# Reordered weight splits in the attention loop, and a re-pipelined pool-mix and branch-projection phase ahead of the gated merge

A Trainium2 kernel in raw Bass, reviewed for correctness before it was run.

## The reference

~~~python
import jax, jax.numpy as jnp
from jax import lax
import numpy as np
D_MODEL = 1024
BATCH = 1
SEQ = 1024
DEPTH = 1
POOL_WINDOWS = (2, 4, 8, 16)
POOL_GROUPS = len(POOL_WINDOWS)
POOL_WIDTH = D_MODEL // 2
POOL_GROUP_DIM = POOL_WIDTH // POOL_GROUPS
HEAD_DIM = 64
ATTN_WIDTH = D_MODEL // 2
N_HEADS = ATTN_WIDTH // HEAD_DIM
Q_BLOCK = 128
N_BRANCHES = 2
D_FF = ((8 * D_MODEL + 3 * 256 - 1) // (3 * 256)) * 256
RMS_EPS = 1e-6
IN_SPLITS = (POOL_WIDTH, ATTN_WIDTH, ATTN_WIDTH, ATTN_WIDTH, N_HEADS, D_MODEL, D_MODEL)
IN_WIDTH = sum(IN_SPLITS)
kernel_name = "hybrid_pool_fox_gated_block"
def rmsnorm(x, g):
    xf = x.astype(jnp.float32)
    r = lax.rsqrt(jnp.mean(xf * xf, axis=-1, keepdims=True) + RMS_EPS)
    return (xf * r).astype(x.dtype) * g
def causal_multiscale_pool(u):
    B, S, _ = u.shape
    ug = u.reshape(B, S, POOL_GROUPS, POOL_GROUP_DIM)
    c = jnp.cumsum(ug.astype(jnp.float32), axis=1)
    t = jnp.arange(S)
    outs = []
    for g, w in enumerate(POOL_WINDOWS):
        cg = c[:, :, g]
        c_prev = jnp.pad(cg, ((0, 0), (w, 0), (0, 0)))[:, :S]
        cnt = jnp.minimum(t + 1, w).astype(jnp.float32)[None, :, None]
        outs.append((cg - c_prev) / cnt)
    mean = jnp.stack(outs, axis=2)
    return (mean - ug.astype(jnp.float32)).astype(u.dtype)
def forgetting_attention(q, k, v, log_f):
    B, S, H, Dh = q.shape
    q = q.transpose(0, 2, 1, 3)
    k = k.transpose(0, 2, 1, 3)
    v = v.transpose(0, 2, 1, 3)
    F = jnp.cumsum(log_f, axis=1).transpose(0, 2, 1)
    scale = HEAD_DIM ** -0.5
    outs = []
    for i in range(S // Q_BLOCK):
        lo, hi = i * Q_BLOCK, (i + 1) * Q_BLOCK
        s = jnp.einsum('bhqd,bhkd->bhqk', q[:, :, lo:hi], k[:, :, :hi]).astype(jnp.float32) * scale
        s = s + F[:, :, lo:hi, None] - F[:, :, None, :hi]
        mask = (lo + jnp.arange(Q_BLOCK))[:, None] >= jnp.arange(hi)[None, :]
        s = jnp.where(mask, s, -jnp.inf)
        p = jax.nn.softmax(s, axis=-1).astype(v.dtype)
        outs.append(jnp.einsum('bhqk,bhkd->bhqd', p, v[:, :, :hi]))
    o = jnp.concatenate(outs, axis=2)
    return o.transpose(0, 2, 1, 3).reshape(B, S, H * Dh)
def setup_inputs(seed: int = 0) -> dict:
    key = jax.random.key(seed)
    ks = jax.random.split(key, 16)
    f32 = jnp.float32
    n = lambda k, shape, fan_in: jax.random.normal(k, shape, f32) * (fan_in ** -0.5)
    return {
        "x": jax.random.normal(ks[0], (BATCH, SEQ, D_MODEL), f32),
        "norm1_g": 1.0 + 0.02 * jax.random.normal(ks[1], (DEPTH, D_MODEL), f32),
        "w_in": n(ks[2], (DEPTH, D_MODEL, IN_WIDTH), D_MODEL),
        "b_forget": 2.0 + 0.5 * jax.random.normal(ks[3], (DEPTH, N_HEADS), f32),
        "pool_mix": n(ks[4], (DEPTH, POOL_GROUPS, POOL_GROUP_DIM, POOL_GROUP_DIM), POOL_GROUP_DIM),
        "pool_scale": 1.0 + 0.1 * jax.random.normal(ks[5], (DEPTH, POOL_WIDTH), f32),
        "w_pool_out": n(ks[6], (DEPTH, POOL_WIDTH, D_MODEL), POOL_WIDTH),
        "w_attn_out": n(ks[7], (DEPTH, ATTN_WIDTH, D_MODEL), ATTN_WIDTH),
        "w_out": n(ks[8], (DEPTH, D_MODEL, D_MODEL), D_MODEL),
        "norm2_g": 1.0 + 0.02 * jax.random.normal(ks[9], (DEPTH, D_MODEL), f32),
        "w_ffn_gate": n(ks[10], (DEPTH, D_MODEL, D_FF), D_MODEL),
        "w_ffn_up": n(ks[11], (DEPTH, D_MODEL, D_FF), D_MODEL),
        "w_ffn_down": n(ks[12], (DEPTH, D_FF, D_MODEL), D_FF),
        "norm_f_g": 1.0 + 0.02 * jax.random.normal(ks[13], (D_MODEL,), f32),
    }
def reference(x, norm1_g, w_in, b_forget, pool_mix, pool_scale, w_pool_out, w_attn_out, w_out,
              norm2_g, w_ffn_gate, w_ffn_up, w_ffn_down, norm_f_g):
    B, S, _ = x.shape
    offs = np.cumsum((0,) + IN_SPLITS)
    for l in range(DEPTH):
        h = rmsnorm(x, norm1_g[l])
        z = h @ w_in[l]
        u, q, k, v, fl, gp, ga = [z[..., int(offs[i]):int(offs[i + 1])] for i in range(len(IN_SPLITS))]
        p = causal_multiscale_pool(u)
        p = jnp.einsum('bsgc,gcd->bsgd', p, pool_mix[l]).reshape(B, S, POOL_WIDTH) * pool_scale[l]
        pool_y = p @ w_pool_out[l]
        log_f = jax.nn.log_sigmoid(fl.astype(jnp.float32) + b_forget[l].astype(jnp.float32))
        a = forgetting_attention(q.reshape(B, S, N_HEADS, HEAD_DIM), k.reshape(B, S, N_HEADS, HEAD_DIM),
                                 v.reshape(B, S, N_HEADS, HEAD_DIM), log_f)
        attn_y = a @ w_attn_out[l]
        merged = jax.nn.sigmoid(gp) * pool_y + jax.nn.sigmoid(ga) * attn_y
        x = x + merged @ w_out[l]
        h2 = rmsnorm(x, norm2_g[l])
        x = x + (jax.nn.silu(h2 @ w_ffn_gate[l]) * (h2 @ w_ffn_up[l])) @ w_ffn_down[l]
    return rmsnorm(x, norm_f_g)
_drawn_inputs = setup_inputs
def setup_inputs(seed=0):
    import zlib
    import numpy as np
    out = dict(_drawn_inputs(seed))
    spreads = {}
    factors = {'norm1_g': 4.346, 'norm2_g': 4.239, 'norm_f_g': 2.742}
    for name, (base, spread) in spreads.items():
        noise = np.random.default_rng([zlib.crc32(name.encode()), seed]).standard_normal(out[name].shape)
        drawn = base * np.exp(spread * noise) if base else spread * noise
        out[name] = __import__('jax').numpy.asarray(drawn.astype(out[name].dtype))
    for name, factor in factors.items():
        out[name] = (out[name] * factor).astype(out[name].dtype)
    return out
~~~

## The kernel before

This version passed the check below.

Parts that the change does not touch are left out, as marked.

~~~python
import concourse.bass as bass
from concourse import mybir
from contextlib import ExitStack
P = 128
S = 1024
D = 1024
NT = S // P
KD = D // P
HALF = 512
BW = 512
NH = 8
DH = 64
NG = 4
DFF = 2816
KF = DFF // P
EPS = 1e-6
NEG = -1.0e30
COL_U, COL_Q, COL_K, COL_V = 0, BW, 2 * BW, 3 * BW
COL_F = 4 * BW
COL_GP = COL_F + NH
COL_GA = COL_GP + D
VF = BW + NH
VH = VF // 2
C_U3 = 14
C_GATE = C_U3 + 1
C_OUT = C_GATE + 3 * KD
C_FFN = C_OUT + 2 * KD
C_DOWN = C_FFN + 2 * KF
C_END = C_DOWN + 2 * KF
ROUNDS = [1 if (s % 8) < 4 else 2 for s in range(16)]
RSUM = [0]
for _s in range(32):
    RSUM.append(RSUM[-1] + ROUNDS[_s % 16])
RPAIR = RSUM[16]
FILL = {1: (0, 0, 8), 2: (0, 8, 16), 3: (0, 16, 24), 4: (1, 0, 12), 5: (1, 12, 24),
        6: (2, 0, 8), 7: (2, 8, 16), 8: (2, 16, 24), 9: (3, 0, 12), 10: (3, 12, 24),
        11: (4, 0, 12), 12: (4, 12, 24), 13: (5, 0, 8), 14: (5, 8, 16), 15: (5, 16, 24)}
FILL_LAST = {3: (4, 0, 6), 4: (4, 6, 12), 5: (4, 12, 18), 6: (4, 18, 24),
             11: (5, 0, 6), 12: (5, 6, 12), 13: (5, 12, 18), 14: (5, 18, 24)}
AHEAD = 3
# ... lines 41 to 47 left out
def hybrid_block(nc, x, norm1_g, w_in, b_forget, pool_mix, pool_scale, w_pool_out, w_attn_out,
                 w_out, norm2_g, w_gate, w_up, w_down, norm_f_g, out):
    f32, f32r = mybir.dt.float32, mybir.dt.float32r
    ACT, ALU, AX = mybir.ActivationFunctionType, mybir.AluOpType, mybir.AxisListType
# ... lines 52 to 62 left out
    frow_q = nc.dram_tensor("frow_q", (NH, 4, S), f32, kind="Internal").ap()
    frow_k = nc.dram_tensor("frow_k", (NH, 4, S), f32, kind="Internal").ap()
    at_d = nc.dram_tensor("at_d", (NH, DH, S), f32, kind="Internal").ap()
    at_rows = at_d.rearrange("h d t -> (h d) t")
    u_d = nc.dram_tensor("u_d", (NG, P, S), f32, kind="Internal").ap()
    x2_d = nc.dram_tensor("x2_d", (NT, P, D), f32, kind="Internal").ap()
    ctx = ExitStack()
    with ctx:
        base = -(-nc.sbuf_base // 32) * 32
        slab_words = (nc.sbuf_usable_end - base) // 4 // 8 * 8 - 16
        ctx.enter_context(nc.sbuf_tensor("slab", [P, slab_words], f32))
# ... lines 74 to 186 left out
        ps = ctx.enter_context(nc.psum_tensor("ps", [P, 8, HALF], f32))
        ps_flat = ps[:].rearrange("p b n -> p (b n)")
        def sem(name):
            return ctx.enter_context(nc.semaphore(name))
# ... lines 191 to 242 left out
        def _(sp):
            def load_chunk(c, dc, src0, src1):
                wait(sp, s_wlo, c - 1 + dc)
                sp.dma_start(w_raw[c % 2][:, 0:512], src0).then_inc(s_wraw[c % 2], 16)
                sp.dma_start(w_raw[c % 2][:, 512:1024], src1).then_inc(s_wraw[c % 2], 16)
            def load_cols(c, dc, w, col):
                wait(sp, s_wlo, c - 1 + dc)
                for j in range(2):
                    sp.dma_start(w_raw[c % 2][:, 512 * j:512 * j + 512].rearrange("p (k m) -> p k m", m=P),
                                 w[:, 4 * j:4 * j + 4, bass.ds(col, P)]).then_inc(s_wraw[c % 2], 16)
            def load_half(c, w, col, k0):
                wait(sp, s_wlo, c - 1)
                for j in range(2):
                    sp.dma_start(w_raw[c % 2][:, 256 * j:256 * j + 256].rearrange("p (k m) -> p k m", m=P),
                                 w[:, k0 + 2 * j:k0 + 2 * j + 2, col:col + P]).then_inc(s_wraw[c % 2], 16)
            def load_x(j, u):
                wait(sp, s_xn, 2 * j + u - 1)
# ... lines 260 to 287 left out
            def store_at(p, g4):
                wait(sp, s_pvev, 4 * p + g4 + 1)
                sp.dma_start(at_d[2 * p + g4 // 2, :, HALF * (g4 % 2):HALF * (g4 % 2) + HALF],
                             at_st[g4 % 2][:]).then_inc(s_atst[g4 % 2], 16)
            wait(sp, s_z, 4)
            load_frows(0, 0)
            def load_branches(c, dc, col):
                wait(sp, s_wlo, c - 1 + dc)
                for i, w in enumerate((wpool_d, wattn_d)):
                    sp.dma_start(w_raw[c % 2][:, 512 * i:512 * i + 512].rearrange("p (k m) -> p k m", m=P),
# ... lines 298 to 322 left out
            wait(sp, s_atst[1], 16 * 8)
            wait(sp, s_pvev, 16)
            sp.dma_start(mix_raw[:], mix_d).then_inc(s_mixw, 16)
            for g in range(NG):
# ... lines 327 to 331 left out
            for n in range(1, 3):
                sp.dma_start(u_sb[n % 2][:], u_d[NG - 1 - n]).then_inc(s_uld[n % 2], 16)
            for n in range(2, 4):
                wait(sp, s_alo, n - 1)
# ... lines 336 to 350 left out
            for n in range(2 * KD):
# ... lines 352 to 356 left out
                if n == 3:
                    wait(sp, s_py, 2 * KD)
                    wait(sp, s_ay, 2 * KD)
                if 3 <= n < 3 + NT:
                    sp.dma_start(x2[:, n - 3, :], x_d[n - 3]).then_inc(s_xr[(n - 3) // 4], 16)
# ... lines 362 to 385 left out
        def _(pool):
            g = nc.gpsimd
            def w_low(c, dc=0, width=1024):
                end = c in (C_FFN - 1, C_END - 1)
                hi, lo = (w_end_hi, w_end_lo) if end else (w_hi[c % 2], w_lo[c % 2])
                wait(pool, s_whi, c + 1 + dc)
                g.tensor_tensor(lo[:, 0:width], w_raw[c % 2][:, 0:width], hi[:, 0:width].bitcast(f32),
                                ALU.subtract).then_inc(s_wlo, 1)
            def inv_root(n, col):
                wait(pool, s_var, n + 1)
                g.tensor_tensor(rstd[:, bass.ds(col, 1)], var[:, bass.ds(col, 1)], neg_half[:],
                                ALU.pow).then_inc(s_rstd, 1)
            g.memset(neg_half[:], -0.5).then_inc(s_cid, 1)
            g.memset(ident[:], 0.0).then_inc(s_cid, 1)
            pool.wait_ge(s_cid, 2)
            g.affine_select(out=ident[:], in_=ident[:], compare_op=ALU.not_equal, fill=1.0, base=0,
                            pattern=[[-1, P]], channel_multiplier=1).then_inc(s_const, 1)
# ... lines 403 to 407 left out
            g.memset(f_one[:], 1.0).then_inc(s_const, 1)
            pool.wait_ge(s_cid, 4)
            g.affine_select(out=mask_f[:], in_=mask_f[:], compare_op=ALU.is_ge, fill=NEG, base=0,
                            pattern=[[-1, P]], channel_multiplier=1).then_inc(s_const, 1)
# ... lines 412 to 420 left out
            def stack_low(p, e):
                r = slice(DH * e, DH * e + DH)
                wait(pool, s_std, 3 * (2 * p + e) + 3)
                wait(pool, s_z, 4)
                if not isinstance(p, int) or 2 * p + e > 1:
                    wait(pool, s_s, 16 * p + (0 if e else -8))
                g.tensor_tensor(k2[e][r, :], k_raw[r, :], k1[e][r, :].bitcast(f32),
                                ALU.subtract).then_inc(s_stp, 1)
                wait(pool, s_stp, 2 * p + e + 1)
            def v_low(p, e):
                wait(pool, s_vshi, 2 * p + e + 1)
                g.tensor_tensor(vs[e][:, :, DH:2 * DH], v_raw[:, :, bass.ds((2 * p + e) * DH, DH)],
                                vs[e][:, :, 0:DH].bitcast(f32), ALU.subtract).then_inc(s_vslo, 1)
            wait(pool, s_v, NT)
            wait(pool, s_wlo, 2)
            for e in range(2):
                r = slice(DH * (1 - e), DH * (1 - e) + DH)
                g.memset(q2[e][r, :].bitcast(f32), 0.0).then_inc(s_z, 1)
                g.memset(k2[e][r, :].bitcast(f32), 0.0).then_inc(s_z, 1)
                wait(pool, s_z, 2 * e + 2)
            v_low(0, 0)
            w_low(2)
            w_low(3)
            stack_low(0, 0)
            def attention(p, last):
                stack_low(p, 1)
                v_low(p, 1)
                if not last:
                    w_low(4, 4 * p, 512)
                    stack_low(p + 1, 0)
                    w_low(5, 4 * p, 512)
                    v_low(p + 1, 0)
                    w_low(6, 4 * p)
                    w_low(7, 4 * p)
                    wait(pool, s_wlo, 4 * p + 8)
                else:
                    w_low(C_GATE + 1)
            attention(0, False)
            with pool.Fori(1, 3) as p:
                attention(p, False)
            attention(3, True)
            wait(pool, s_mixhi, 1)
            g.tensor_tensor(mix_lo[:], mix_raw[:], mix_hi[:].bitcast(f32), ALU.subtract).then_inc(s_mixlo, 1)
            def a_low(n):
                wait(pool, s_ahi, n + 1)
                g.tensor_tensor(a_lo[:, n, :], a_raw[n % 2][:], a_hi[:, n, :].bitcast(f32),
                                ALU.subtract).then_inc(s_alo, 1)
            for n in range(NG):
                a_low(n)
                if n == 1:
                    w_low(C_GATE + 2)
            for i in range(1, 6):
                w_low(C_GATE + 2 + i)
            with pool.Fori(1, KD // 2) as j:
                for i in range(6):
                    w_low(C_GATE + 2 + i, 6 * j)
# ... lines 477 to 503 left out
        def _(act):
            a = nc.scalar
            def w_high(c, dc=0, width=1024):
                wait(act, s_wraw[c % 2], 32 * (c // 2 + 1) + 16 * dc)
                hi = w_end_hi if c in (C_FFN - 1, C_END - 1) else w_hi[c % 2]
                a.activation(hi[:, 0:width], w_raw[c % 2][:, 0:width], ACT.Copy).then_inc(s_whi, 1)
            def square(j, u):
                wait(act, s_x[u], 16 * (j + 1))
# ... lines 512 to 553 left out
            a.activation(fl[:], fe[:], ACT.Ln, bias=1.0).then_inc(s_fa, 1)
            def evac_qk(p, n, bank):
                wait(act, s_pj, qk_units(p, n))
                dst = (q_raw, k_raw)[n // 2]
# ... lines 558 to 599 left out
            def evac_pv(p, g4):
                wait(act, s_pv, 4 * p + g4 + 1)
                wait(act, s_pvev, 4 * p + g4)
                a.activation(pv_tmp[:], ps[DH:2 * DH, 6, :], ACT.Copy).then_inc(s_pvt, 1)
            def f_high(b):
# ... lines 605 to 620 left out
            evac_qk(0, 3, 4)
            w_high(3)
            softmax_exp(0, 0)
            p_high(0, 0)
            softmax_exp(0, 1)
            act.wait_ge(s_fst, 64)
            def attention(p, last):
                for s in range(16):
                    if s == 0:
                        stack_high(p, 1)
                    if s < 15 or not last:
                        p_high(p, s + 1)
                    if s < 14 or not last:
                        softmax_exp(p, s + 2)
                    unit, _, until = (FILL_LAST if last else FILL).get(s, (0, 0, 0))
                    unit = unit if until == 24 else None
                    if unit == 0:
                        wait(act, s_std, 3 * (2 * p + 2))
                        wait(act, s_stp, 2 * p + 2)
                    if unit in (0, 1, 2, 3):
                        evac_qk(p + 1, unit, 7)
                    elif unit is not None:
                        evac_u(p, unit - 4, last)
                    evac_t(p, s)
                    if s in (4, 8, 12):
                        evac_pv(p, s // 4 - 1)
                    if s == 1:
                        v_high(p, 1)
                    if last:
                        if unit == 5:
                            w_high(C_GATE + 1)
                        continue
                    if unit in (1, 3):
                        w_high(4 + unit // 2, 4 * p, 512)
                    if unit == 5:
                        w_high(6, 4 * p)
                        w_high(7, 4 * p)
                    if s == 7:
                        stack_high(p + 1, 0)
                    if s == 12:
                        v_high(p + 1, 0)
                evac_pv(p, 3)
            attention(0, False)
            with act.Fori(1, 3) as p:
                attention(p, False)
            attention(3, True)
            act.wait_ge(s_mixw, 16 * (1 + NG))
            a.activation(mix_hi[:], mix_raw[:], ACT.Copy).then_inc(s_mixhi, 1)
            def a_high(n):
                wait(act, s_araw[n % 2], 16 * (n // 2 + 1))
                a.activation(a_hi[:, n, :], a_raw[n % 2][:], ACT.Copy).then_inc(s_ahi, 1)
            def pool_high(n):
                wait(act, s_pool, n + 1)
                wait(act, s_mix, 2 * (n - 1))
                a.activation(pool_hi[n % 2][:], pool[:], ACT.Copy).then_inc(s_plh, 1)
            def pp_high(n):
                g = NG - 1 - n
                for b in range(2):
                    wait(act, s_mix, 2 * n + b + 1)
                    a.activation(pp_hi[:, g, HALF * b:HALF * b + HALF], ps[:, 4 + 2 * (n % 2) + b, :], ACT.Copy,
                                 scale=pscale[:, g:g + 1]).then_inc(s_pph, 1)
            def sigmoids(m, i):
                s_in, s_done, dst, bank = ((s_gp, s_sgp, sig_p, 0), (s_ga, s_sga, sig_a, 2))[i]
                for b in range(2):
                    wait(act, s_in, 2 * m + b + 1)
                    if b == 0:
                        wait(act, s_mrg, m)
                    a.activation(dst[:, HALF * b:HALF * b + HALF], ps[:, bank + b, :],
                                 ACT.Sigmoid).then_inc(s_done, 1)
            def gates(j, u):
                m, c = 2 * j + u, C_GATE + 3 * u
                for i in range(2):
                    sigmoids(m, i)
                    w_high(c + 2 + i, 6 * j)
                wait(act, s_ay, 2 * m + 2)
                w_high(c + 4, 6 * j)
            a_high(0)
            a_high(1)
            pool_high(0)
            sigmoids(0, 0)
            w_high(C_GATE + 2)
            pp_high(0)
            pool_high(1)
            a_high(2)
            a_high(3)
            sigmoids(0, 1)
            w_high(C_GATE + 3)
            for n in (1, 2):
                pp_high(n)
                pool_high(n + 1)
            pp_high(3)
            wait(act, s_ay, 2)
            w_high(C_GATE + 4)
            gates(0, 1)
            with act.Fori(1, KD // 2) as j:
                for u in range(2):
                    gates(j, u)
            def left_high(n, src, k, hh, dst):
                a.activation(dst[n % 2][:], src[:, k, HALF * hh:HALF * hh + HALF] if isinstance(k, int)
                             else src[:, bass.ds(k, 1), HALF * hh:HALF * hh + HALF].rearrange("p o n -> p (o n)"),
                             ACT.Copy).then_inc(s_lhi, 1)
            def norm_square(n, src, junk):
                wait(act, s_sq, n)
                a.activation(junk[:], src, ACT.Square, accum_out=ssq[:, n:n + 1]).then_inc(s_sq, 1)
            act.wait_ge(s_mrg, 2)
            left_high(0, merged, 0, 0, le_hi)
            left_high(1, merged, 1, 0, le_hi)
            for n in range(2 * KD - 2):
                if n == KD - 1:
                    wait(act, s_tile, 4)
                else:
                    wait(act, s_kused, n + 1 - n // KD)
                wait(act, s_mrg, min(n + 3, KD))
                left_high(n + 2, merged, (n + 2) % KD, (n + 2) // KD, le_hi)
                if n < 2 * KD - 3:
                    w_high(C_OUT + 2 + n)
                if n == 2 * KD - 4:
                    w_high(C_FFN - 1)
# ... lines 739 to 816 left out
        def _(dve):
            v = nc.vector
            def variance(n):
                wait(dve, s_sq, n + 1)
                v.tensor_scalar(var[:, bass.ds(n, 1)], ssq[:, bass.ds(n, 1)], 1.0 / D, EPS,
                                ALU.mult, ALU.add).then_inc(s_var, 1)
            def normalise(n, dst, src, done):
                wait(dve, s_rstd, n + 1)
                v.scalar_tensor_tensor(dst, src, rstd[:, bass.ds(n, 1)], gain[:],
                                       ALU.mult, ALU.mult).then_inc(done, 1)
            def norm_x(j, u):
                variance(2 * j + u)
                wait(dve, s_tp, 2 * (2 * j + u - 1))
                normalise(2 * j + u, xn[u][:], xt[u][:], s_xn)
            def low_h(j, u):
                t = 2 * j + u
                wait(dve, s_v, t - 1)
                for b in range(2):
                    wait(dve, s_hshi, 2 * t + b + 1)
                    wait(dve, s_hthi, 2 * t + b + 1)
                    v.tensor_tensor(hs_lo[u][:, 4 * b:4 * b + 4, :],
                                    ps[:, 2 * u + b, :].rearrange("p (k n) -> p k n", n=P),
                                    hs_hi[u][:, 4 * b:4 * b + 4, :].bitcast(f32),
                                    ALU.subtract).then_inc(s_hslo, 1)
                wait(dve, s_hslo, 2 * t + 2)
                v.tensor_copy(h_lo[:, :, bass.ds(t * P, P)], hs_lo[u][:].bitcast(f32)).then_inc(s_htlo, 1)
# ... lines 843 to 852 left out
            for i in range(4):
# ... lines 854 to 856 left out
                v.tensor_tensor(wv_lo[:, 2 * i:2 * i + 2, :], wv_raw[:, 2 * i:2 * i + 2, :],
                                wv_hi[:, 2 * i:2 * i + 2, :].bitcast(f32), ALU.subtract).then_inc(s_wvlo, 1)
            def stage_a(j):
                norm_x(j + 1, 0)
# ... lines 861 to 882 left out
            dve.wait_ge(s_fa, 2)
            v.scalar_tensor_tensor(fe[:], fz[:], 0.0, fl[:], ALU.min, ALU.subtract).then_inc(s_fz, 1)
            dve.wait_ge(s_fcum, 1)
            v.tensor_copy(fa[:], ps[:, 0, 0:NT * NH].rearrange("p (t h) -> p t h", h=NH)).then_inc(s_fz, 1)
            for b in range(2):
                dve.wait_ge(s_fhi, 2 * b + 2)
                dst = f_hi[:, 1, HALF * b:HALF * b + HALF]
                v.tensor_tensor(dst.bitcast(f32r), ps[0:NH, 1 + b, :], f_hi[:, 0, HALF * b:HALF * b + HALF],
                                ALU.subtract).then_inc(s_flo, 1)
                dve.wait_ge(s_flo, 2 * b + 1)
                v.tensor_scalar(f_neg[:, 1, HALF * b:HALF * b + HALF], dst, -1.0, None,
                                ALU.mult).then_inc(s_flo, 1)
            def stack_q(p, e):
# ... lines 896 to 900 left out
                v.tensor_tensor(q1[e][o, :], q_raw[r, :], q2[e][r, :].bitcast(f32),
                                ALU.subtract).then_inc(s_std, 1)
            def stack_k(p, e):
                r = slice(DH * e, DH * e + DH)
# ... lines 905 to 918 left out
            def p_low(p, s):
# ... lines 920 to 923 left out
                v.scalar_tensor_tensor(p_lo[s % 2][:, 0:n], p_raw[s % 2][:, 0:n], rowinv[s % 2][:],
                                       p_hi[s % 2][:, 0:n].bitcast(f32), ALU.mult,
                                       ALU.subtract).then_inc(s_plo, 1)
            def evac_t(p, s):
                i = s % 8
# ... lines 929 to 935 left out
            def evac_pv(p, g4):
                wait(dve, s_pvt, 4 * p + g4 + 1)
                wait(dve, s_atst[g4 % 2], 16 * (2 * p + g4 // 2))
                v.tensor_tensor(at_st[g4 % 2][:], ps[0:DH, 6, :], pv_tmp[:], ALU.add).then_inc(s_pvev, 1)
            dve.wait_ge(s_z, 4)
            stack_q(0, 0)
# ... lines 942 to 949 left out
            def attention(p, last):
                for s in range(16):
# ... lines 952 to 961 left out
                    if s in (4, 8, 12):
                        evac_pv(p, s // 4 - 1)
                    if s == 8 and not last:
                        stack_q(p + 1, 0)
                    if s == 10 and not last:
                        stack_k(p + 1, 0)
                evac_pv(p, 3)
            attention(0, False)
            with dve.Fori(1, 3) as p:
                attention(p, False)
            attention(3, True)
            link = [0]
            def chain(ins):
                link[0] += 1
                ins.then_inc(s_dve, 1)
                dve.wait_ge(s_dve, link[0])
            def pp_low(n):
                g = NG - 1 - n
                for b in range(2):
                    wait(dve, s_pph, 2 * n + b + 1)
                    v.scalar_tensor_tensor(pp_lo[:, g, HALF * b:HALF * b + HALF],
                                           ps[:, 4 + 2 * (n % 2) + b, :], pscale[:, g:g + 1],
                                           pp_hi[:, g, HALF * b:HALF * b + HALF].bitcast(f32),
                                           ALU.mult, ALU.subtract).then_inc(s_ppl, 1)
            for n in range(NG):
                g = NG - 1 - n
                w = 2 << g
                if n == 0:
                    wait(dve, s_pjev, fill_units(3, 6, True))
                else:
                    wait(dve, s_uld[n % 2], 16 * ((n + 1) // 2))
                u = u_sb[n % 2] if n else u_st
                cur = u
                for i in range(g + 1):
                    d = 1 << i
                    nxt = win[i % 2]
                    v.tensor_copy(nxt[:, 0:d], cur[:, 0:d])
                    chain(v.tensor_tensor(nxt[:, d:S], cur[:, d:S], cur[:, 0:S - d], ALU.add))
                    cur = nxt
                wait(dve, s_plh, n)
                wait(dve, s_pll, n)
                v.tensor_tensor(head_tmp[:, 0:w], cur[:, 0:w], inv_cnt[:, 0:w], ALU.mult)
                chain(v.scalar_tensor_tensor(pool[:, w:S], cur[:, w:S], 1.0 / w, u[:, w:S],
                                             ALU.mult, ALU.subtract))
                v.tensor_tensor(pool[:, 0:w], head_tmp[:, 0:w], u[:, 0:w], ALU.subtract).then_inc(s_pool, 1)
                wait(dve, s_plh, n + 1)
                wait(dve, s_mix, 2 * (n - 1))
                v.tensor_tensor(pool_lo[n % 2][:], pool[:], pool_hi[n % 2][:].bitcast(f32),
                                ALU.subtract).then_inc(s_pll, 1)
                if n:
                    pp_low(n - 1)
            pp_low(NG - 1)
            def merge(j):
                for u in range(2):
                    m = 2 * j + u
                    for s_in, s_gate, sig, bank in ((s_py, s_sgp, sig_p, 4), (s_ay, s_sga, sig_a, 6)):
                        for b in range(2):
                            wait(dve, s_gate, 2 * m + b + 1)
                            wait(dve, s_in, 2 * m + b + 1)
                            h = slice(HALF * b, HALF * b + HALF)
                            v.tensor_tensor(sig[:, h], ps[:, bank + b, :], sig[:, h], ALU.mult).then_inc(s_mul, 1)
                    wait(dve, s_mul, 4 * m + 4)
                    v.tensor_tensor(merged[:, bass.ds(m, 1), :],
                                    sig_p[:].rearrange("p (o n) -> p o n", o=1),
                                    sig_a[:].rearrange("p (o n) -> p o n", o=1), ALU.add).then_inc(s_mrg, 1)
            merge(0)
            with dve.Fori(1, KD // 2) as j:
                merge(j)
            def left_low(n, src, k, hh, hi, lo):
                s_ap = (src[:, k, HALF * hh:HALF * hh + HALF] if isinstance(k, int)
                        else src[:, bass.ds(k, 1), HALF * hh:HALF * hh + HALF].rearrange("p o n -> p (o n)"))
                v.tensor_tensor(lo[n % 2][:], s_ap, hi[n % 2][:].bitcast(f32), ALU.subtract).then_inc(s_llo, 1)
            def add_tile(t, n, dst):
                wait(dve, s_tile, n + 1)
# ... lines 1036 to 1038 left out
            def h2_low(t):
                for b in range(2):
                    wait(dve, s_h2hi, 2 * t + b + 1)
                    hd = h_hi[:, 4 * b:4 * b + 4, t * P:t * P + P]
                    v.tensor_tensor(h_lo[:, 4 * b:4 * b + 4, t * P:t * P + P],
                                    ps[:, 2 * (t if t < 4 else t % 2) + b, :].rearrange("p (k n) -> p k n", n=P),
                                    hd.bitcast(f32), ALU.subtract).then_inc(s_h2lo, 1)
            def norm2(t):
                normalise(KD + t, xn2[:, t, :], x2[:, t, :], s_xn2)
# ... lines 1048 to 1128 left out
        def _(pe):
            mm = nc.tensor.matmul
            def group(bank, stats, movs, first=True, last=True):
                n = len(stats)
                for i in range(n):
                    ins = mm(bank, stats[i], movs[i], start=first and i == 0, stop=last and i == n - 1)
                return ins
            def three(wh, wl, hh, hl):
                return wh + wh + wl, hh + hl + hh
            def w_tiles(c, k0, n):
                cut = lambda t: [t[c % 2][:, P * k:P * k + P] for k in range(k0, k0 + n)]
                return cut(w_hi), cut(w_lo)
            def cols(hi, lo, b, n, k0=0):
                cut = lambda t: [t[:, k, HALF * b:HALF * b + HALF] for k in range(k0, k0 + n)]
                return cut(hi), cut(lo)
            def column_product(c, b, bank):
                return group(ps[:, bank, :], *three(*w_tiles(c, 0, KD), *cols(h_hi, h_lo, b, KD)))
            def transpose_x(j, u):
# ... lines 1147 to 1186 left out
            for n in range(4):
                if n % 2 == 0:
                    wait(pe, s_wlo, 1 + n // 2)
                column_product(n // 2, n % 2, 7 - n).then_inc(s_pj, 1)
                if n == 0:
# ... lines 1192 to 1225 left out
            def transposes(p, s, r):
                i = s % 8
                n = min(4, i + 1 - 4 * r)
                for src, ready, free, done, bank in ((p_hi, s_phi, s_evh, s_th, 4), (p_lo, s_plo, s_evl, s_tl, 5)):
# ... lines 1230 to 1232 left out
                    for k in range(n):
                        ins = nc.tensor.transpose(ps[:, bank, P * k:P * k + P].bitcast(f32r),
                                                  src[s % 2][:, (4 * r + k) * P:(4 * r + k + 1) * P], ident_r[:])
                    ins.then_inc(done, 1)
            def values(p, s):
                e, g = s // 8, (s % 8) // 4
                wait(pe, s_vslo, 2 * p + e + 1)
                wait(pe, s_evh, RPAIR * p + RSUM[s + 1])
                wait(pe, s_evl, RPAIR * p + RSUM[s + 1])
                wait(pe, s_pvev, 4 * p + s // 4)
                nk = 4 * g + 4
                for x_, pt in enumerate((pt_hi, pt_lo)):
                    for k in range(nk):
                        q0 = max(0, k - 4 * g) * P
                        ins = mm(ps[:, 6, q0:HALF], vs[e][:, k, :], pt[:, k, q0:HALF],
                                 start=(x_ == 0 and k == 0), stop=(x_ == 1 and k == nk - 1))
                ins.then_inc(s_pv, 1)
            def fill(p, s, last):
                n, a, b = (FILL_LAST if last else FILL)[s]
                if a == 0:
                    wait(pe, s_pjev, fill_units(p, n, last))
                    if n % 2 == 0:
                        wait(pe, s_wlo, C_U3 + 1 if last else 4 * p + (3, 4, 6)[n // 2])
                if n < 4 or last:
                    st, mv = three(*w_tiles(n // 2 % 2, 0, KD), *cols(h_hi, h_lo, n % 2, KD))
                else:
                    st, mv = [], []
                    for k0 in range(0, KD, 4):
                        part = three(*w_tiles(k0 // 4, 0, 4), *cols(h_hi, h_lo, n % 2, 4, k0))
                        st, mv = st + part[0], mv + part[1]
                ins = group(ps[:, 7, :], st[a:b], mv[a:b], first=(a == 0), last=(b == 3 * KD))
                if b == 3 * KD:
                    ins.then_inc(s_pj, 1)
            pe.wait_ge(s_cid, 6)
            pe.wait_ge(s_flo, 4)
            pe.wait_ge(s_fhi, 4)
            for s in range(AHEAD):
                scores(0, s)
            def attention(p, last):
                for s in range(16):
                    if s in (FILL_LAST if last else FILL):
                        fill(p, s, last)
                    transposes(p, s, 0)
                    if s + AHEAD < 16 or not last:
                        scores(p, s + AHEAD)
                    if ROUNDS[s] == 2:
                        transposes(p, s, 1)
                    if s % 4 == 3:
                        values(p, s)
            attention(0, False)
            with pe.Fori(1, 3) as p:
                attention(p, False)
            attention(3, True)
            def mix(n):
                g = NG - 1 - n
                wait(pe, s_mixlo, 1)
                wait(pe, s_plh, n + 1)
                wait(pe, s_pll, n + 1)
                wait(pe, s_pph, 2 * (n - 1))
                wait(pe, s_ppl, 2 * (n - 1))
                for b in range(2):
                    h = slice(HALF * b, HALF * b + HALF)
                    w, l = mix_hi[:, g, :], mix_lo[:, g, :]
                    hi, lo = pool_hi[n % 2][:, h], pool_lo[n % 2][:, h]
                    group(ps[:, 4 + 2 * (n % 2) + b, :], [w, w, l], [hi, lo, hi]).then_inc(s_mix, 1)
            pe.wait_ge(s_exp, 64)
            pe.wait_ge(s_evh, 4 * RPAIR)
            pe.wait_ge(s_evl, 4 * RPAIR)
            pe.wait_ge(s_pvev, 16)
            def gated(j):
                for u in range(2):
                    m, c = 2 * j + u, C_GATE + 3 * u
                    for i, (done, free, bank) in enumerate(((s_gp, s_sgp, 0), (s_ga, s_sga, 2))):
                        wait(pe, s_wlo, c + i + 1 + 6 * j)
                        wait(pe, free, 2 * m)
                        for b in range(2):
                            column_product(c + i, b, bank + b).then_inc(done, 1)
                        if i == 0 and isinstance(m, int) and m == 0:
                            mix(0)
                    wait(pe, s_wlo, c + 3 + 6 * j)
                    wait(pe, s_mrg, m)
                    if isinstance(m, int) and m == 0:
                        for n in range(1, NG):
                            mix(n)
                        pe.wait_ge(s_ppl, 2 * NG)
                        pe.wait_ge(s_pph, 2 * NG)
                        pe.wait_ge(s_alo, NG)
                    for hi, lo, k0, done, bank in ((pp_hi, pp_lo, 0, s_py, 4), (a_hi, a_lo, 4, s_ay, 6)):
                        for b in range(2):
                            group(ps[:, bank + b, :],
                                  *three(*w_tiles(c + 2, k0, 4), *cols(hi, lo, b, 4))).then_inc(done, 1)
            gated(0)
            with pe.Fori(1, KD // 2) as j:
                gated(j)
            def row_tile(t, n, c, lhi, llo, first, last):
                cut = slice(P * t, P * t + P)
                hi, lo = lhi[n % 2][:, cut], llo[n % 2][:, cut]
                whi, wlo = (w_end_hi, w_end_lo) if c in (C_FFN - 1, C_END - 1) else (w_hi[c % 2], w_lo[c % 2])
                for i, (l, w) in enumerate(((hi, whi), (hi, wlo), (lo, whi))):
                    for f in range(2):
                        ins = mm(ps[:, 2 * t + f, :], l, w[:, HALF * f:HALF * f + HALF],
                                 start=first and i == 0, stop=last and i == 2)
                return ins
            def row_step(n, c, lhi, llo, first, last, free=None):
                for t in range(4):
                    if free is not None:
                        free(t)
                    ins = row_tile(t, n, c, lhi, llo, first, last)
                    if last:
                        ins.then_inc(s_tile, 1)
                if not last:
                    ins.then_inc(s_kused, 1)
            def row_end(n, c, lhi, llo, l0=0):
                pe.wait_ge(s_wlo, c + 1)
                pe.wait_ge(s_llo, l0 + n + 1)
                for t in range(4):
                    row_tile(t, n, c, lhi, llo, False, False)
                    if t == 0:
                        pe.wait_ge(s_wlo, c + 2)
                        pe.wait_ge(s_llo, l0 + n + 2)
                    row_tile(t, n + 1, c + 1, lhi, llo, False, True).then_inc(s_tile, 1)
# ... lines 1354 to 1358 left out
            for n in range(2 * KD - 2):
                pe.wait_ge(s_wlo, C_OUT + n + 1)
                pe.wait_ge(s_llo, n + 1)
                row_step(n, C_OUT + n, le_hi, le_lo, n % KD == 0, n % KD == KD - 1,
# ... lines 1363 to 1379 left out
            def ffn(m, dm):
                for i, done in enumerate((s_fg, s_fu)):
                    wait(pe, s_wlo, C_FFN + 2 * m + i + 1 + 2 * dm)
                    wait(pe, s_silu if i == 0 else s_prod, 2 * m + 2 * dm - 2)
                    for b in range(2):
                        column_product(C_FFN + i, b, 4 - 4 * (m % 2) + 2 * i + b).then_inc(done, 1)
            for b in range(2):
                pe.wait_ge(s_h2lo, NT * (b + 1))
                pe.wait_ge(s_h2hi, NT * (b + 1))
                for i, done in enumerate((s_fg, s_fu)):
                    wait(pe, s_wlo, C_FFN + i + 1)
                    column_product(C_FFN + i, b, 4 + 2 * i + b).then_inc(done, 1)
                    if b == 0 and i == 0:
                        for t in range(6, 8):
# ... lines 1394 to 1400 left out
            def down(n, dn, first=False, last=False, free=None):
                wait(pe, s_wlo, C_DOWN + n + 1 + dn)
                wait(pe, s_llo, l0 + n + 1 + dn)
                row_step(n, C_DOWN + n, lg_hi, lg_lo, first, last, free)
# ... lines 1405 to 1415 left out
_INS = ["x", "norm1_g", "w_in", "b_forget", "pool_mix", "pool_scale", "w_pool_out", "w_attn_out",
        "w_out", "norm2_g", "w_ffn_gate", "w_ffn_up", "w_ffn_down", "norm_f_g"]
def kernel(**inputs):
# ... lines 1419 to 1423 left out
    for name in _INS:
        a = np.ascontiguousarray(inputs[name])
        arrays[f"in_{name}"] = a
        args.append(nc.dram_tensor(f"in_{name}", a.shape, mybir.dt.from_np(a.dtype), kind="ExternalInput").ap())
    out = nc.dram_tensor("out_0", (1, S, D), mybir.dt.float32, kind="ExternalOutput").ap()
# ... lines 1429 to 1432 left out
~~~

## The change

The change shortens stalls around the hand-over from attention to the gated merge. In the attention loop, chunk 5 of the weights is split into its high and low parts earlier, and the fill matmuls wait for each half of the U weights only when they need it. After attention, the pooling chain on VectorE runs one window ahead of its low-part and projection work. For the first merge tile the attention projection is issued before the pool projection, so TensorE has work while the last mixed pool groups are still being evacuated.

~~~diff
--- before.py
+++ after.py
@@ -446,10 +446,10 @@
                 stack_low(p, 1)
                 v_low(p, 1)
                 if not last:
                     w_low(4, 4 * p, 512)
+                    w_low(5, 4 * p, 512)
                     stack_low(p + 1, 0)
-                    w_low(5, 4 * p, 512)
                     v_low(p + 1, 0)
                     w_low(6, 4 * p)
                     w_low(7, 4 * p)
                     wait(pool, s_wlo, 4 * p + 8)
@@ -640,8 +640,10 @@
                     if unit in (0, 1, 2, 3):
                         evac_qk(p + 1, unit, 7)
                     elif unit is not None:
                         evac_u(p, unit - 4, last)
+                    if unit == 3:
+                        w_high(5, 4 * p, 512)
                     evac_t(p, s)
                     if s in (4, 8, 12):
                         evac_pv(p, s // 4 - 1)
                     if s == 1:
@@ -649,10 +651,10 @@
                     if last:
                         if unit == 5:
                             w_high(C_GATE + 1)
                         continue
-                    if unit in (1, 3):
-                        w_high(4 + unit // 2, 4 * p, 512)
+                    if unit == 1:
+                        w_high(4, 4 * p, 512)
                     if unit == 5:
                         w_high(6, 4 * p)
                         w_high(7, 4 * p)
                     if s == 7:
@@ -693,24 +695,24 @@
                     sigmoids(m, i)
                     w_high(c + 2 + i, 6 * j)
                 wait(act, s_ay, 2 * m + 2)
                 w_high(c + 4, 6 * j)
+            pool_high(0)
             a_high(0)
             a_high(1)
-            pool_high(0)
             sigmoids(0, 0)
             w_high(C_GATE + 2)
             pp_high(0)
             pool_high(1)
             a_high(2)
             a_high(3)
+            pool_high(2)
             sigmoids(0, 1)
             w_high(C_GATE + 3)
-            for n in (1, 2):
+            pool_high(3)
+            for n in range(1, NG):
                 pp_high(n)
-                pool_high(n + 1)
-            pp_high(3)
-            wait(act, s_ay, 2)
+            wait(act, s_py, 2)
             w_high(C_GATE + 4)
             gates(0, 1)
             with act.Fori(1, KD // 2) as j:
                 for u in range(2):
@@ -982,8 +984,13 @@
                     v.scalar_tensor_tensor(pp_lo[:, g, HALF * b:HALF * b + HALF],
                                            ps[:, 4 + 2 * (n % 2) + b, :], pscale[:, g:g + 1],
                                            pp_hi[:, g, HALF * b:HALF * b + HALF].bitcast(f32),
                                            ALU.mult, ALU.subtract).then_inc(s_ppl, 1)
+            def pool_low_part(n):
+                wait(dve, s_plh, n + 1)
+                wait(dve, s_mix, 2 * (n - 1))
+                v.tensor_tensor(pool_lo[n % 2][:], pool[:], pool_hi[n % 2][:].bitcast(f32),
+                                ALU.subtract).then_inc(s_pll, 1)
             for n in range(NG):
                 g = NG - 1 - n
                 w = 2 << g
                 if n == 0:
@@ -997,21 +1004,22 @@
                     nxt = win[i % 2]
                     v.tensor_copy(nxt[:, 0:d], cur[:, 0:d])
                     chain(v.tensor_tensor(nxt[:, d:S], cur[:, d:S], cur[:, 0:S - d], ALU.add))
                     cur = nxt
+                if n >= 2:
+                    pool_low_part(n - 1)
+                if n == 2:
+                    pp_low(0)
                 wait(dve, s_plh, n)
                 wait(dve, s_pll, n)
                 v.tensor_tensor(head_tmp[:, 0:w], cur[:, 0:w], inv_cnt[:, 0:w], ALU.mult)
                 chain(v.scalar_tensor_tensor(pool[:, w:S], cur[:, w:S], 1.0 / w, u[:, w:S],
                                              ALU.mult, ALU.subtract))
                 v.tensor_tensor(pool[:, 0:w], head_tmp[:, 0:w], u[:, 0:w], ALU.subtract).then_inc(s_pool, 1)
-                wait(dve, s_plh, n + 1)
-                wait(dve, s_mix, 2 * (n - 1))
-                v.tensor_tensor(pool_lo[n % 2][:], pool[:], pool_hi[n % 2][:].bitcast(f32),
-                                ALU.subtract).then_inc(s_pll, 1)
-                if n:
-                    pp_low(n - 1)
-            pp_low(NG - 1)
+                if n in (0, NG - 1):
+                    pool_low_part(n)
+            for n in range(1, NG):
+                pp_low(n)
             def merge(j):
                 for u in range(2):
                     m = 2 * j + u
                     for s_in, s_gate, sig, bank in ((s_py, s_sgp, sig_p, 4), (s_ay, s_sga, sig_a, 6)):
@@ -1251,9 +1259,11 @@
                 n, a, b = (FILL_LAST if last else FILL)[s]
                 if a == 0:
                     wait(pe, s_pjev, fill_units(p, n, last))
                     if n % 2 == 0:
-                        wait(pe, s_wlo, C_U3 + 1 if last else 4 * p + (3, 4, 6)[n // 2])
+                        wait(pe, s_wlo, C_U3 + 1 if last else 4 * p + 3 + n // 2)
+                if n == 4 and b > 12 and not last:
+                    wait(pe, s_wlo, 4 * p + 6)
                 if n < 4 or last:
                     st, mv = three(*w_tiles(n // 2 % 2, 0, KD), *cols(h_hi, h_lo, n % 2, KD))
                 else:
                     st, mv = [], []
@@ -1297,9 +1307,8 @@
                     group(ps[:, 4 + 2 * (n % 2) + b, :], [w, w, l], [hi, lo, hi]).then_inc(s_mix, 1)
             pe.wait_ge(s_exp, 64)
             pe.wait_ge(s_evh, 4 * RPAIR)
             pe.wait_ge(s_evl, 4 * RPAIR)
-            pe.wait_ge(s_pvev, 16)
             def gated(j):
                 for u in range(2):
                     m, c = 2 * j + u, C_GATE + 3 * u
                     for i, (done, free, bank) in enumerate(((s_gp, s_sgp, 0), (s_ga, s_sga, 2))):
@@ -1310,15 +1319,19 @@
                         if i == 0 and isinstance(m, int) and m == 0:
                             mix(0)
                     wait(pe, s_wlo, c + 3 + 6 * j)
                     wait(pe, s_mrg, m)
+                    branches = [(pp_hi, pp_lo, 0, s_py, 4), (a_hi, a_lo, 4, s_ay, 6)]
                     if isinstance(m, int) and m == 0:
+                        pe.wait_ge(s_pvev, 16)
                         for n in range(1, NG):
                             mix(n)
-                        pe.wait_ge(s_ppl, 2 * NG)
-                        pe.wait_ge(s_pph, 2 * NG)
                         pe.wait_ge(s_alo, NG)
-                    for hi, lo, k0, done, bank in ((pp_hi, pp_lo, 0, s_py, 4), (a_hi, a_lo, 4, s_ay, 6)):
+                        branches.reverse()
+                    for hi, lo, k0, done, bank in branches:
+                        if isinstance(m, int) and m == 0 and done is s_py:
+                            pe.wait_ge(s_ppl, 2 * NG)
+                            pe.wait_ge(s_pph, 2 * NG)
                         for b in range(2):
                             group(ps[:, bank + b, :],
                                   *three(*w_tiles(c + 2, k0, 4), *cols(hi, lo, b, 4))).then_inc(done, 1)
             gated(0)
~~~

## The check

The check is the build for the chip, then a run in the instruction-level simulator with its race detector on. The run must end, and the outputs must be finite and agree with the reference within bounds. The ways it can end:

A. it passes
B. a data race: two accesses to the same memory (SBUF, PSUM or DRAM) that nothing orders, a PSUM bank conflict among them
C. a semaphore race: a wait that different increments can meet, or an increment or clear that is not ordered with a wait and can change what the wait sees
D. deadlock or hang: instructions wait on each other for ever, whether the build finds the cycle, the simulator stops, or the run times out
E. NaN or inf turns up in an output or on the way
F. wrong values: finite, but they differ from the reference by more than the check allows
G. a read of memory that was never written or still holds another tile's data, or an access out of bounds
H. the build refuses the kernel: no space, an operand or instruction that the hardware rules do not allow, or a check of the builder such as low-precision accumulation
I. the chip stops the program with an error

## The review, before the run

**PSUM banks 6 and 7 in `gated(0)`, m = 0 (least trust).** `mix(n)` writes `ps[:, 4 + 2 * (n % 2) + b, :]`, so mix(0) and mix(2) use banks 4 and 5, and mix(1) and mix(3) use banks 6 and 7. ScalarE reads them in `pp_high(n)` and VectorE in `pp_low(n)`. Inside the mix sequence reuse is guarded: mix(3) waits for `s_pph` and `s_ppl` at `2 * (n - 1)` = 4, so pp(1) has left banks 6 and 7.

What follows mix(3) has changed. Previously PE waited for `s_ppl` and `s_pph` at `2 * NG` = 8 before either branch. Now `branches.reverse()` puts `(a_hi, a_lo, 4, s_ay, 6)` first, and the two waits sit under `done is s_py`. The attention branch therefore writes banks 6 and 7 having waited only for `s_pvev` 16, mix(3)'s own waits and `s_alo` 4.

Those banks then hold mix(3)'s result. Its readers are `pp_high(3)`, which starts only at `s_mix` 7 and 8, and `pp_low(3)`, which waits for `s_pph` 7 and 8. No wait holds the attention branch behind them:
- `s_alo` 4 comes from GpSimd's `a_low(3)`, which waits for `a_high(3)`, which ScalarE issues before `pool_high(2)`, well before `pp_high(3)`.
- The counts mix(3) waits for cover only pp(0) and pp(1).

After mix(3), PE runs straight into a group whose first matmul starts a new accumulation in bank 6. Meanwhile ScalarE must still read that bank, and VectorE after it. This is an unordered write against reads, and a same-bank access by two engines. Without a detector, group 0 of `pp_hi`/`pp_lo` would take attention sums. The 8-count waits suffice for the pool branch in banks 4 and 5, but arrive too late for 6 and 7.

**The removed early `s_pvev` wait.** The first gate products write banks 0 to 3, covered by `s_exp` 64. mix(0) writes banks 4 and 5, covered by `s_evh` and `s_evl`. Bank 6 is guarded by the wait now before mix(1). Bank 7 is ordered through VectorE's `s_pjev` wait and `s_pll`. Safe.

**`pool`, `pool_hi`, `pool_lo`.** VectorE writes pool(n) after `s_plh` and `s_pll` reach n. `pool_low_part` is issued in the order 0, 1, 2, 3, giving `s_pll` 1 to 4. Reuse of `pool_lo[n % 2]` and `pool_hi[n % 2]` waits for `s_mix` 2(n-1). Safe.

**`win` and `head_tmp`.** At n = 1 the final subtract is no longer followed at once by a wait on `s_plh`. The next window writes `win` and reads `u_sb[0]`, neither of which that subtract touches. `head_tmp` is rewritten only after `s_plh` 2, which follows `s_pool` 2. Safe.

**Deadlock in this phase.** pp_high(0) needs mix(0), which needs `s_plh` 1 and `s_pll` 1. pool_high(2) needs `s_mix` 2; pool_high(3) needs `s_mix` 4. mix(2) needs `s_ppl` 2, from pp_low(0) at n = 2. mix(3) needs `s_ppl` 4, after pool_low_part(3). No cycle found in the visible code.

**`w_hi[1]` reuse.** `w_high(C_GATE + 4)` now waits for `s_py` 2, which matches the pool branch coming last.

**Attention weights.** Each pair but the last takes `s_wlo` from 4p+4 to 4p+8 in unchanged chunk order. Unit 4's first 12 terms use chunk 4 only and wait for 4p+5. Step 12 has b = 24 and waits for 4p+6 before chunk 5. `w_high(5)` follows `evac_qk(p + 1, 3, 7)`, whose `s_pj` wait proves PE has finished with `w_hi[1]` and `w_lo[1]`. Unit 3 never occurs in the last pair.

**`stack_low(p + 1, 0)` after `w_low(5)`.** It now follows ScalarE step 10. PE first needs the next pair's scores at step 13, and step 10 does not depend on them. No cycle.

Shapes, dtypes and operand forms are unchanged.

Chances: A 3%, B 90%, C 1%, D 2%, E 0.5%, F 2%, G 0.5%, H 0.5%, I 0.5%.

Forecast: B.

## The result

The version failed with a data race.

~~~text
PsumBankConflict: PSUM bank conflict (core 0): Activation READ(ps) and the earlier PE WRITE(ps) both use PSUM bank 6, partitions 0-31, and nothing orders them: the earlier instruction is PE instruction #2186 and engine Activation is only synchronized with PE instructions through #2181. Two engines may not access one 2048-byte PSUM bank within the same 32-partition quadrant at the same time, reads included and whether or not their bytes overlap (here partitions 0-127 on PE and 0-127 on Activation): the bank is one single-ported RAM per partition and the hardware does not arbitrate. On trn2 the NEFF runs to completion and NRT reports TRAINIUM_NC_ERROR_TYPE_PSUM_COLLISION (NRT_EXEC_COMPLETED_WITH_ERR, code 1004), a colliding read can return corrupted data and a colliding Activation or DVE write is mostly dropped; measured for every pairing of a PE write, an Activation read or write and a DVE read or write in one block, clean across quadrants and across banks. Order the two with a semaphore wait, or put them on different banks. (neuron-cc's scheduler fences such pairs, in a pass concourse does not run; Tile serializes the accesses to each PSUM bank.)
Prior Instruction I-6448 :  PE Matmult out=[dt.float32@ps_set+3072:[[4096, 128], [1, 512]]] in=[dt.float32r@a_hi_122_set+1024:[[4096, 128], [1, 512]], dt.float32r@w_hi1_52_set+640:[[1024, 128], [1, 128]]] start_tensor_calc=False stop_tensor_calc=False tile_size=(128, 128) tile_position=(0, 0) 
Current Instruction I-2060 : ACT Activation wait:S[s_mix]>=7 out=[dt.float32r@pp_hi_124_set:[[4096, 128], [1, 512]]] in=[dt.float32@ps_set+3072:[[4096, 128], [1, 512]], 0, dt.float32@pscale_77_set:[[4, 128], [1, 1]], 0] func=ActivationFunctionType.Copy  update:S[s_pph]++1
~~~

## The repair

A later version passed the same check. Against the failing version:

~~~diff
--- before.py
+++ after.py
@@ -673,19 +673,19 @@
                 a.activation(a_hi[:, n, :], a_raw[n % 2][:], ACT.Copy).then_inc(s_ahi, 1)
             def pool_high(n):
                 wait(act, s_pool, n + 1)
                 wait(act, s_mix, 2 * (n - 1))
                 a.activation(pool_hi[n % 2][:], pool[:], ACT.Copy).then_inc(s_plh, 1)
             def pp_high(n):
                 g = NG - 1 - n
                 for b in range(2):
                     wait(act, s_mix, 2 * n + b + 1)
-                    a.activation(pp_hi[:, g, HALF * b:HALF * b + HALF], ps[:, 4 + 2 * (n % 2) + b, :], ACT.Copy,
+                    a.activation(pp_hi[:, g, HALF * b:HALF * b + HALF], ps[:, 6 - 2 * (n % 2) + b, :], ACT.Copy,
                                  scale=pscale[:, g:g + 1]).then_inc(s_pph, 1)
             def sigmoids(m, i):
                 s_in, s_done, dst, bank = ((s_gp, s_sgp, sig_p, 0), (s_ga, s_sga, sig_a, 2))[i]
                 for b in range(2):
                     wait(act, s_in, 2 * m + b + 1)
                     if b == 0:
                         wait(act, s_mrg, m)
                     a.activation(dst[:, HALF * b:HALF * b + HALF], ps[:, bank + b, :],
                                  ACT.Sigmoid).then_inc(s_done, 1)
@@ -976,19 +976,19 @@
             def chain(ins):
                 link[0] += 1
                 ins.then_inc(s_dve, 1)
                 dve.wait_ge(s_dve, link[0])
             def pp_low(n):
                 g = NG - 1 - n
                 for b in range(2):
                     wait(dve, s_pph, 2 * n + b + 1)
                     v.scalar_tensor_tensor(pp_lo[:, g, HALF * b:HALF * b + HALF],
-                                           ps[:, 4 + 2 * (n % 2) + b, :], pscale[:, g:g + 1],
+                                           ps[:, 6 - 2 * (n % 2) + b, :], pscale[:, g:g + 1],
                                            pp_hi[:, g, HALF * b:HALF * b + HALF].bitcast(f32),
                                            ALU.mult, ALU.subtract).then_inc(s_ppl, 1)
             def pool_low_part(n):
                 wait(dve, s_plh, n + 1)
                 wait(dve, s_mix, 2 * (n - 1))
                 v.tensor_tensor(pool_lo[n % 2][:], pool[:], pool_hi[n % 2][:].bitcast(f32),
                                 ALU.subtract).then_inc(s_pll, 1)
             for n in range(NG):
                 g = NG - 1 - n
@@ -1289,49 +1289,51 @@
                         transposes(p, s, 1)
                     if s % 4 == 3:
                         values(p, s)
             attention(0, False)
             with pe.Fori(1, 3) as p:
                 attention(p, False)
             attention(3, True)
             def mix(n):
                 g = NG - 1 - n
+                wait(pe, s_pvev, 16)
                 wait(pe, s_mixlo, 1)
                 wait(pe, s_plh, n + 1)
                 wait(pe, s_pll, n + 1)
                 wait(pe, s_pph, 2 * (n - 1))
                 wait(pe, s_ppl, 2 * (n - 1))
                 for b in range(2):
                     h = slice(HALF * b, HALF * b + HALF)
                     w, l = mix_hi[:, g, :], mix_lo[:, g, :]
                     hi, lo = pool_hi[n % 2][:, h], pool_lo[n % 2][:, h]
-                    group(ps[:, 4 + 2 * (n % 2) + b, :], [w, w, l], [hi, lo, hi]).then_inc(s_mix, 1)
+                    group(ps[:, 6 - 2 * (n % 2) + b, :], [w, w, l], [hi, lo, hi]).then_inc(s_mix, 1)
             pe.wait_ge(s_exp, 64)
             pe.wait_ge(s_evh, 4 * RPAIR)
             pe.wait_ge(s_evl, 4 * RPAIR)
             def gated(j):
                 for u in range(2):
                     m, c = 2 * j + u, C_GATE + 3 * u
                     for i, (done, free, bank) in enumerate(((s_gp, s_sgp, 0), (s_ga, s_sga, 2))):
                         wait(pe, s_wlo, c + i + 1 + 6 * j)
                         wait(pe, free, 2 * m)
                         for b in range(2):
                             column_product(c + i, b, bank + b).then_inc(done, 1)
                         if i == 0 and isinstance(m, int) and m == 0:
                             mix(0)
                     wait(pe, s_wlo, c + 3 + 6 * j)
                     wait(pe, s_mrg, m)
                     branches = [(pp_hi, pp_lo, 0, s_py, 4), (a_hi, a_lo, 4, s_ay, 6)]
                     if isinstance(m, int) and m == 0:
-                        pe.wait_ge(s_pvev, 16)
                         for n in range(1, NG):
                             mix(n)
                         pe.wait_ge(s_alo, NG)
+                        pe.wait_ge(s_ppl, 2 * NG - 2)
+                        pe.wait_ge(s_pph, 2 * NG - 2)
                         branches.reverse()
                     for hi, lo, k0, done, bank in branches:
                         if isinstance(m, int) and m == 0 and done is s_py:
                             pe.wait_ge(s_ppl, 2 * NG)
                             pe.wait_ge(s_pph, 2 * NG)
                         for b in range(2):
                             group(ps[:, bank + b, :],
                                   *three(*w_tiles(c + 2, k0, 4), *cols(hi, lo, b, 4))).then_inc(done, 1)
             gated(0)
~~~

## Which parts matter

Each of these was run through the same check:

- the repair without its part at lines 1298 to 1298 (from `wait(pe, s_mixlo, 1)`) of the failing version: passed the check
- the repair without its part at lines 1325 to 1325 (from `pe.wait_ge(s_pvev, 16)`) of the failing version: passed the check
- only the part of the repair at lines 985 to 985 (from `ps[:, 4 + 2 * (n % 2) + b, :], pscale[:, g:g + 1],`) of the failing version: failed with a data race ("PsumBankConflict: PSUM bank conflict (core 0): PE WRITE(ps) and the earlier DVE READ(ps) both use PSUM bank 6, partitions 0-31, and nothing orders them: the earlier instruction is DVE instruction #426 and engine PE is only synchronized with DVE instructions through #425. Two engines may not access one 2048-byte PSUM bank within the same 32-partition quadrant at the same time, reads included and whether or not their bytes overlap (here partitions 0-127 on DVE and 0-127 on PE): the bank is one single-ported RAM per partition and the hardware does not arbit")
- only the part of the repair at lines 1307 to 1307 (from `group(ps[:, 4 + 2 * (n % 2) + b, :], [w, w, l], [hi, lo, hi]).then_inc`) of the failing version: failed with a data race ("PsumBankConflict: PSUM bank conflict (core 0): PE WRITE(ps) and the earlier DVE READ(ps) both use PSUM bank 4, partitions 0-31, and nothing orders them: the earlier instruction is DVE instruction #426 and engine PE is only synchronized with DVE instructions through #425. Two engines may not access one 2048-byte PSUM bank within the same 32-partition quadrant at the same time, reads included and whether or not their bytes overlap (here partitions 0-127 on DVE and 0-127 on PE): the bank is one single-ported RAM per partition and the hardware does not arbit")
- only the part of the repair at lines 1329 to 1329 (from `branches.reverse()`) of the failing version: failed with a data race ("PsumBankConflict: PSUM bank conflict (core 0): PE WRITE(ps) and the earlier Activation READ(ps) both use PSUM bank 6, partitions 0-31, and nothing orders them: the earlier instruction is Activation instruction #385 and engine PE is only synchronized with Activation instructions through #384. Two engines may not access one 2048-byte PSUM bank within the same 32-partition quadrant at the same time, reads included and whether or not their bytes overlap (here partitions 0-127 on Activation and 0-127 on PE): the bank is one single-ported RAM per partition and")
- the repair without its part at lines 985 to 985 (from `ps[:, 4 + 2 * (n % 2) + b, :], pscale[:, g:g + 1],`) of the failing version: failed with a data race ("PsumBankConflict: PSUM bank conflict (core 0): PE WRITE(ps) and the earlier DVE READ(ps) both use PSUM bank 4, partitions 0-31, and nothing orders them: the earlier instruction is DVE instruction #426 and engine PE is only synchronized with DVE instructions through #425. Two engines may not access one 2048-byte PSUM bank within the same 32-partition quadrant at the same time, reads included and whether or not their bytes overlap (here partitions 0-127 on DVE and 0-127 on PE): the bank is one single-ported RAM per partition and the hardware does not arbit")

## Why

**The fault.** mix(1) and mix(3) write PSUM banks 6 and 7, because `group(ps[:, 4 + 2 * (n % 2) + b, :], ...)` gives 6 + b for odd n. mix(3) is the last of the four. Its sums are read out by `pp_high(3)` on ScalarE and then by `pp_low(3)` on VectorE.

In the version before, PE waited for `s_ppl` and `s_pph` at `2 * NG` = 8 ahead of both branches. The change moved those two waits under `done is s_py`. It also added `branches.reverse()`, so for m = 0 the attention branch `(a_hi, a_lo, 4, s_ay, 6)` runs first, into banks 6 and 7. Between mix(3) and that branch PE waits only for `s_alo`. mix(3) itself waits for `s_pph` and `s_ppl` at `2 * (n - 1)` = 4, which covers pp(0) and pp(1). Nothing holds PE for pp(3).

**The tool's message.**
- The read waits for `s_mix` >= 7. That is `2 * n + b + 1` with n = 3 and b = 0, so it is the first read of `pp_high(3)`.
- Offset 3072 is 6 × 512, the start of bank 6.
- The earlier write takes `a_hi` at +1024 (row 1) and `w_hi1` at +640 (tile 5). In `three(...)` with k0 = 4, that is the second matmul of the attention group for b = 0.
- The numbers fit if waits are not counted. PE #2181 is the last matmul of mix(3) for b = 0, #2182 to #2184 are b = 1, and #2185 and #2186 open the attention group.

The attention write had thus come before the read of mix(3)'s sum in the simulated run.

**The repair.** Two parts together remove the fault.
- The bank expression becomes `6 - 2 * (n % 2) + b` in `mix`, `pp_high` and `pp_low`. mix(3) now ends in banks 4 and 5, and mix(2) is the last user of 6 and 7.
- `pe.wait_ge(s_ppl, 2 * NG - 2)` and the same for `s_pph` hold the attention branch until counts of 6, which means pp(0) to pp(2) are done. The pool branch writes banks 4 and 5 after the old waits for 8, which cover pp(3).

This is a cure: each write now follows the last reader of its bank, and the attention branch can still run while pp(3) drains.

**What the runs of parts show.**
- The new waits alone fail on bank 6, with PE synchronised to Activation through #384 against a read at #385. With the old banks, pp(3) still holds bank 6, so a count of 6 is too small.
- Changing only the bank in `pp_low`, or only the bank in `mix`, fails with new conflicts. So does the repair without the `pp_low` part. Writer and readers must move together. By count order the DVE read at #426 fits `pp_low(0)`, issued right after `pool_low_part(1)`, against mix(1), which waits for `s_pll` 2 but not for `s_ppl`.
- The added `wait(pe, s_pvev, 16)` in `mix` and the removal of the one in `gated` are each unnecessary: the repair passes with either one alone left out. The code agrees. VectorE issues its last `evac_pv(p, 3)` before the pooling work, and `mix` already waits for `s_pll`.

**Not settled.** The bank swap without the new waits was not run. By the code it would leave mix(2)'s banks open to the attention branch, since mix(3) waits only for 4. Moving the waits for 8 back ahead of both branches while keeping the reversed order was not run either. By the code it would order the accesses, at the cost of the overlap.

## On a chip

Yes, it could do harm: the Trainium skill's PSUM page says a TensorE write and a ScalarE or VectorE access to one bank and quadrant at the same time raise `PSUM_COLLISION` (status 1004), and that colliding reads return wrong data. Even without an overlap in time, the code lets the attention group replace mix(3)'s sums before `pp_high(3)` or `pp_low(3)` has read them, so pool group 0 could be silently wrong. No chip run is shown.

## The review in hindsight

The review forecast B and named the pair the tool reported. The deciding step was to list the banks by parity ("mix(1) and mix(3) use banks 6 and 7") and then to count what PE had waited for before the attention branch: `s_pvev`, mix(3)'s own waits for 4, and `s_alo` 4, none of which follows pp(3).

It also saw that the moved waits for 8 "suffice for the pool branch in banks 4 and 5, but arrive too late for 6 and 7". The repair builds on the same distinction.

One sentence is too strong: group 0 "would take attention sums". Nothing orders the two sides, so on a chip the outcome depends on timing. In the simulated run the write did come first.

## What to carry to other kernels

When two consumers are reordered and a shared wait is moved into one of them, list which PSUM banks each consumer overwrites and who last reads each bank. Then check that the wait standing before each write covers that reader's count. When banks are exchanged to make room for overlap, change the writer and every reader together: in the runs above, moving only the bank in `mix` or only the bank in `pp_low` produced a new conflict, and adding waits of 6 without moving the banks left the old one in place.
